# A change to a kernel

A Trainium2 kernel in raw Bass. Each change is traced through the code before it is run; then its result is given, and at the end why.

## The inputs

From the reference program:

~~~python
D_MODEL = 1024
BATCH = 1
SEQ = 256
DEPTH = 1
POOL_GROUPS = 4
POOL_WINDOWS = (2, 4, 8, 16)
POOL_GROUP_W = 128
POOL_W = POOL_GROUPS * POOL_GROUP_W
POOL_OUT_GROUP_W = D_MODEL // POOL_GROUPS
ATTN_HEADS = 16
HEAD_DIM = 64
ATTN_W = ATTN_HEADS * HEAD_DIM
Q_BLOCK = 128
N_BRANCH = 2
IN_W = POOL_W + 3 * ATTN_W + ATTN_HEADS + N_BRANCH * D_MODEL
PEER_HEADS = 8
N_KEYS = 128
N_EXPERTS = N_KEYS * N_KEYS
PEER_HALF = 128
PEER_KEY_DIM = 2 * PEER_HALF
PEER_TOPK = 16
TOK_CHUNK = 128
N_MOD = 6
EPS = 1e-6
NEG_INF = -1e30
DEPTH_2 = 2
N_A_LAYERS = DEPTH_2 // 2
N_B_LAYERS = DEPTH_2 - N_A_LAYERS
D_FF = 2816
RWKV_HEAD = 64
RWKV_HEADS = D_MODEL // RWKV_HEAD
LORA_DECAY = 64
LORA_AAA = 64
LORA_GATE = 160
RWKV_LN_EPS = 64e-5
N_SHIFT_MIX = 6
DIFF_HEAD = 64
DIFF_HEADS = D_MODEL // (2 * DIFF_HEAD)
DIFF_V_HEAD = 2 * DIFF_HEAD
NORM_EPS = 1e-6
SUBLN_EPS = 1e-5
_drawn_inputs = setup_inputs
def setup_inputs(seed=0):
    out = dict(first_inputs(seed))
    for name, value in second_inputs(seed + 1).items():
        if name != "x":
            out[name + "_2"] = value
    return out
def setup_inputs(seed=0):
    import zlib
    import numpy as np
    out = dict(_drawn_inputs(seed))
    spreads = {}
    factors = {'norm1_g': 3.675,
     'pool_scale': 4.824,
     'norm2_g': 8.656,
     'ffn_norm_2': 3.25,
     'mix_norm_2': 4.357,
     'rwkv_w1_2': 7.176,
     'rwkv_w2_2': 6.918,
     'rwkv_a0_2': 4.648,
     'rwkv_k_k_2': 64.0,
     'rwkv_k_a_2': 8.0,
     'rwkv_ln_g_2': 64.0,
     'rwkv_ln_b_2': 64.0,
     'kv_norm_2': 44.414,
     'k_norm_2': 52.389,
     'diff_q_norm_2': 64.0,
     'diff_subln_2': 64.0,
     'diff_lambda_2': 3.587}
    for name, (base, spread) in spreads.items():
        noise = np.random.default_rng([zlib.crc32(name.encode()), seed]).standard_normal(out[name].shape)
        drawn = base * np.exp(spread * noise) if base else spread * noise
        out[name] = __import__('jax').numpy.asarray(drawn.astype(out[name].dtype))
    for name, factor in factors.items():
        out[name] = (out[name] * factor).astype(out[name].dtype)
    return out
~~~

## The kernel

This version passes the check below. Parts that the changes do not touch are left out, as marked.

~~~python
import math
from contextlib import ExitStack
import concourse.bass as bass
from concourse import mybir
F32 = mybir.dt.float32
F32R = mybir.dt.float32r
U32 = mybir.dt.uint32
I32 = mybir.dt.int32
ALU = mybir.AluOpType
ACT = mybir.ActivationFunctionType
AXX = mybir.AxisListType.X
P = 128
D = 1024
T = 256
KT = D // P
TT = T // P
WRING = 3
SLOTW = 2048
CW = SLOTW // KT
EPS = 1e-6
NEG = -1e30
HEADS, DH = 16, 64
PEER_HEADS, TOPK, NKEYS = 8, 16, 128
# ... lines 24 to 49 left out
        self.engine, self.done, self.count = engine, done, 0
# ... lines 51 to 56 left out
def build_program(nc, A, out):
    ctx = ExitStack()
    with ctx:
# ... lines 60 to 62 left out
        def S(name):
            if name not in sems:
                sems[name] = ctx.enter_context(nc.semaphore(name))
            return sems[name]
# ... lines 67 to 77 left out
        ident = sb("ident", [P, P])
# ... lines 79 to 89 left out
        bank = [ctx.enter_context(nc.psum_tensor(f"bank{i}", [P, 512], F32)) for i in range(8)]
# ... lines 91 to 107 left out
        low16, low_far, up16, up_strict, up_incl = (wkv_masks[:, i, 0:DH] for i in range(5))
# ... lines 109 to 118 left out
        MOD_SLOTS, MOD_FRONT, MOD_W = 24, 8, 2 * D
# ... lines 120 to 210 left out
        def ffn_sp(sp, f):
# ... lines 212 to 214 left out
            def gu(n, i, half, r):
                if not (isinstance(n, int) and n < WRING):
                    sp.wait_ge(S("w_lo"), n - (WRING - 1))
                to = w_raw[r][:, :].rearrange("p (k g c) -> p k g c", k=4, g=2)
# ... lines 219 to 267 left out
        def fresh_products(pe, b, wh, wl, hi, lo, mode, ready, late_low=None):
            hi_ready, lo_ready = ready
            def product(part, k, w, a, first, last):
                if mode == "F":
                    lhs, rhs = w[:, k, part * P:(part + 1) * P], a[:, k, :]
                else:
                    lhs, rhs = a[:, k, part * P:(part + 1) * P], w[:, k, :]
                return pe.matmul(b[:, part * CW:(part + 1) * CW], lhs, rhs, start=first, stop=last, skip_group_check=True)
# ... lines 276 to 291 left out
        def project(pe, n, hi, lo, mode, ready=None):
# ... lines 293 to 304 left out
            for part in range(2):
                for k in range(KT):
                    for m, (wp, ap) in enumerate(((wh, hi), (wh, lo), (wl, hi))):
                        if mode == "F":
                            lhs, rhs = wp[:, k, part * P:(part + 1) * P], ap[:, k, :]
                        else:
                            lhs, rhs = ap[:, k, part * P:(part + 1) * P], wp[:, k, :]
# ... lines 312 to 318 left out
        def norm_parts(n):
            if n == 0:
                parts = [[(tt, slice(0, D))] for tt in range(TT)]
            else:
                parts = [[(tt, slice(j * CW, (j + 1) * CW)) for tt in range(TT)] for j in range(4)]
# ... lines 324 to 353 left out
        def keep_warm(pe, products, b=2):
# ... lines 355 to 378 left out
        def norm_dve(dve, n, scale):
# ... lines 380 to 382 left out
            for kp in range(4):
# ... lines 384 to 389 left out
                for k in (2 * kp, 2 * kp + 1):
                    src = bank[4 + kp][:, (k % 2) * T:(k % 2 + 1) * T]
# ... lines 392 to 483 left out
        def ffn_pe(pe, f):
            base = BASE[f"ffn{f}"]
            norm = FFN_NORM[f]
            def gate_up(n, half, r, b, ready=None):
                pe.wait_ge(S("w_lo"), n + 1)
                wh, wl = (w[r][:, :].rearrange("p (k c) -> p k c", k=4) for w in (w_hi, w_lo))
                def product(j, tt, w, a, first, last):
                    k = 4 * half + j
                    return pe.matmul(bank[b + tt][:, :], a[:, k, tt * P:(tt + 1) * P], w[:, j, :],
                                     start=first and half == 0, stop=last and half == 1, skip_group_check=True)
# ... lines 494 to 531 left out
            def step(i):
# ... lines 533 to 602 left out
        def ffn_act(act, f, hi):
# ... lines 604 to 619 left out
            def act_round(i, b):
                act.wait_ge(S("ffn_turned"), i + (FTILES * f + 1))
                act.activation(act_hi[:, :], bank[b][:, :], ACT.Copy).then_inc(S("ffn_act_hi"), 1)
            def step(i, split, b):
# ... lines 624 to 634 left out
            def residual_out(kp):
                act.wait_ge(S("x_turned"), 16 + kp + 1)
                act.activation(x_tok[:, :, kp * 2 * P:(kp + 1) * 2 * P],
                               bank[3][:, :].rearrange("p (a c) -> p a c", a=TT), ACT.Copy).then_inc(S("tok_out"), 1)
            hi.upto(base + 3)
            act.wait_ge(S("rms_row"), ROOTS.index(norm) + 1 if norm in SUMS else ROOTS.index(5) + 1)
# ... lines 641 to 661 left out
            act.activation(last_hi, bank[2][:, :], ACT.Copy).then_inc(S("ffn_act_hi"), 1)
# ... lines 663 to 671 left out
        def ffn_dve(dve, f, lo):
# ... lines 673 to 676 left out
            if norm in SUMS:
                dve.wait_ge(S("rms_root"), ROOTS.index(norm) + 1)
                dve.reciprocal(rms_column, rms_column).then_inc(S("rms_row"), 1)
                dve.wait_ge(S("rms_row"), ROOTS.index(norm) + 1)
# ... lines 681 to 695 left out
            def step(i, split, b, last=False):
# ... lines 697 to 742 left out
            if f == 0:
                dve.wait_ge(S("mix_squares"), 4 * ROOTS.index(3) + 2)
                first = mix_squares[:, 0:2, :]
                dve.tensor_tensor(first, first, mix_squares[:, 2:4, :], ALU.add).then_inc(S("square_sum"), 1)
            residual_part(2)
            residual_part(3)
        def squares_pool(pool, n):
            o = pool_order[0]
            total = square_total.rearrange("p (a t) -> p a t", a=2)
            for kp in range(1, 4):
                pool.wait_ge(S("mix_squares"), 4 * ROOTS.index(n) + kp + 1)
# ... lines 754 to 758 left out
        def rows(v):
            return v.rearrange("(k p) -> k p", p=P)
        def vector_loads(sp):
            def load(dst, src):
                sp.dma_start(dst, src).then_inc(S("params"), 16)
# ... lines 764 to 781 left out
        def bias_load(act, b):
            for g in range(4):
                c0 = b * MOD_W + g * 512
                act.dma_start(mod_bias[b][32 * g:32 * g + 32, :], A["b_mod"][0, c0:c0 + 512].partition_broadcast(32))\
                   .then_inc(S("mod_bias" if b == 0 else "late_params"), 16)
        def setup_act(act):
            act.dma_start(c_rows, rows(A["c"][0])).then_inc(S("c_loaded"), 16)
# ... lines 789 to 849 left out
        def mod_turn_pe(pe, b):
            pe.wait_ge(S("mod_dve"), MOD_DVE[f"rows{b}"])
# ... lines 852 to 859 left out
            to = bank[0] if b == 0 else mod_bank[b]
# ... lines 861 to 863 left out
        def setup_pe(pe):
            pe.wait_ge(S("consts"), CONSTS["ident"])
            pe.wait_ge(S("c_loaded"), 16)
            pe.transpose(bank[4][:, 0:KT], c_rows, ident[0:KT, 0:KT]).then_inc(S("setup_tr"), 1)
# ... lines 868 to 888 left out
        def mod_columns(dve, b, g0, count, c0):
            dve.wait_ge(S("mod_turn"), MOD_TURN[f"tr{b}"])
            src = (bank[0] if b == 0 else mod_bank[b])[:, :].rearrange("p (j q) -> p j q", q=P)
            dve.tensor_copy(modc[:, c0:c0 + 4 * count].rearrange("p (g j) -> p j g", j=4),
                            src[:, :, 32 * g0:32 * (g0 + count):32]).then_inc(S("mod_dve"), 1)
# ... lines 894 to 899 left out
        def mod_gates(dve, b):
            for i in range(2):
                dve.wait_ge(S("mod_turn"), MOD_TURN[f"gt{b}_{i}"])
                dve.tensor_copy((gt1 if b == 1 else gt2)[:, i * 512:(i + 1) * 512], bank[4 + i][:, :])\
                   .then_inc(S("mod_dve"), 1)
        def setup_dve(dve, lo):
# ... lines 906 to 908 left out
            dve.tensor_copy(c_wide, bank[4][:, 0:KT].unsqueeze(2).to_broadcast([P, KT, 32])).then_inc(S("mod_dve"), 1)
# ... lines 910 to 927 left out
        def block1_pe(pe):
# ... lines 929 to 945 left out
            def scores(p):
# ... lines 947 to 956 left out
                for qt in range(TT):
                    n_keys = P * (qt + 1)
                    for e in range(2):
                        ch = slice(DH * e, DH * (e + 1))
# ... lines 961 to 983 left out
            def values(p):
# ... lines 985 to 987 left out
                for qt, j, kt in ((0, 0, 0), (1, 1, 0), (1, 2, 1)):
                    for e in range(2):
                        h, ch = 2 * p + e, slice(DH * e, DH * (e + 1))
# ... lines 991 to 1008 left out
        def forget_softplus(act):
# ... lines 1010 to 1017 left out
            act.activation(mask_r, amask[:, :], ACT.Copy).then_inc(S("att_consts"), 1)
            act.wait_ge(S("consts"), CONSTS["ident"])
            act.activation(ident_r, ident[:, :], ACT.Copy).then_inc(S("att_consts"), 1)
# ... lines 1021 to 1023 left out
            act.activation(negf_hi[:, P:384], negf, ACT.Copy).then_inc(S("att_consts"), 1)
        def block1_gate_out(act, n):
            j = n - WIN
            if Q0 <= n < K0:
                b, free = evac_ready(act, n)
                act.activation(qT[:, 2 * j:2 * j + 2, :], b[:, :], ACT.Copy, scale=DH ** -0.5).then_inc(free, 1)
# ... lines 1030 to 1035 left out
        def block1_act(act, hi):
# ... lines 1037 to 1056 left out
            def copy_out(h):
# ... lines 1058 to 1060 left out
                act.activation(att_pT[:, h % 4, :], bank[4 + h % 2][:, 0:384], ACT.Copy).then_inc(S("att_pT"), 1)
            def y1_hi(kp):
                act.wait_ge(S("att_out"), 2 * kp + 2)
                act.activation(hh[:, 2 * kp:2 * kp + 2, :], hf[:, 2 * kp:2 * kp + 2, :], ACT.Copy).then_inc(S("y1_hi"), 1)
# ... lines 1065 to 1174 left out
        def pool_windows(dve, o):
            win = big[:, 7 * SLOTW:8 * SLOTW].rearrange("p (b g t) -> p b g t", b=2, g=4)
            src = upool
# ... lines 1178 to 1180 left out
            for level in range(4):
# ... lines 1182 to 1186 left out
                src = dst
# ... lines 1188 to 1203 left out
        def residual_gated(dve, lo, base, gate_bc):
            tmp = big[:, 0:2 * 512].rearrange("p (b a c) -> p b a c", b=2, a=TT)
            for j in range(4):
# ... lines 1207 to 1210 left out
                dve.tensor_tensor(tmp[:, j % 2], two, gate_bc[:, j * CW:(j + 1) * CW].unsqueeze(1)
                                  .to_broadcast([P, TT, CW]), ALU.mult).then_inc(free, 1)
# ... lines 1213 to 1269 left out
        def peer_pe(pe):
# ... lines 1271 to 1296 left out
            def query_piece(n, piece):
# ... lines 1298 to 1303 left out
                part, pair = divmod(piece, KT // 2)
# ... lines 1305 to 1310 left out
            for i in range(STEPS):
                unit, at = divmod(i, TOPK)
# ... lines 1313 to 1330 left out
        def keys_act(act):
            for g in range(4):
                act.wait_ge(S("keys_tr"), g + 1)
                act.activation(keysT[:, 4 * g:4 * g + 4, :], bank[4 + g][:, :], ACT.Copy).then_inc(S("keysT"), 1)
        def peer_act(act, hi):
# ... lines 1336 to 1341 left out
            def query_out(h):
# ... lines 1343 to 1345 left out
                act.activation(query[:, h % 2], b[:, :], ACT.Copy).then_inc(S("query"), 1)
# ... lines 1347 to 1367 left out
            for i in range(STEPS):
                unit, at = divmod(i, TOPK)
# ... lines 1370 to 1480 left out
        def peer_dve(dve, lo, o):
# ... lines 1482 to 1547 left out
            for i in range(STEPS):
                unit, at = divmod(i, TOPK)
# ... lines 1550 to 1553 left out
                if at == 6 and unit < UNITS:
# ... lines 1555 to 1557 left out
                if at == 10 and unit + 2 < UNITS:
                    ranking = rank_experts(dve, o, unit + 2)
                for _ in range(3):
# ... lines 1561 to 1575 left out
        RKV = BASE["rkv"]
# ... lines 1577 to 1580 left out
        rT, kkT, keyT, vT, sig, aT = fm(bigs(3)), fm(bigs(1)), fm(bigs(4)), fm(bigs(5)), fm(bigs(6)), fm(bigs(7))
# ... lines 1582 to 1589 left out
        CHUNK, CHUNKS = 64, T // 64
        chunk_mid = small[:, 0:KT * CHUNKS]
        carry = small[:, 32:32 + (CHUNKS - 1) * KT]
# ... lines 1593 to 1595 left out
        tok_bk = bigs(6).rearrange("p (b w c) -> p b w c", b=2, w=2)
        v_tok = w_raw[(RKV + 12) % WRING][:, :].rearrange("p (c n) -> p c n", c=CHUNKS)
        y_tok = hf[:, :, :].rearrange(flat)
# ... lines 1599 to 1601 left out
        spare = bigs(2).rearrange("p (m n) -> p m n", m=4)
        chain_flat = w_raw[(RKV + 13) % WRING][:, :].rearrange("p (m n) -> p m n", m=4)
        state = chain_flat[:, 3]
        def group(flat512, g):
            return flat512[:, g * T:(g + 1) * T]
        def wkv_matrices(c, g):
            t_inv, n_1, n_2, key_mix, key_out, beta_out = (group(kept[:, c % 2, m], g) for m in range(6))
            return dict(T=t_inv, N1=n_1, N2=n_2, K=key_mix, RK=key_out, RB=beta_out, D=group(spare[:, 0], g),
# ... lines 1610 to 1632 stand in the diff
                      head_rows[:, :]):
                o(pool.memset(m, 1.0))
            o.wait()
            def keep(m, pattern, base, mult, op):
                o(pool.affine_select(out=m, in_=m, compare_op=op, fill=0.0, base=base, pattern=pattern,
                                     channel_multiplier=mult))
                o.wait()
            raw_low16, raw_far, raw_up16, raw_strict, raw_incl = raw_masks
# ... lines 1641 to 1652 left out
            keep(head_rows[:, :], [[1, D // 2]], 0, -DH, ALU.is_ge)
            keep(head_rows[:, :], [[-1, D // 2]], DH - 1, DH, ALU.is_ge)
# ... lines 1655 to 1657 left out
        def lora_loads(pool):
            pool.wait_ge(S("x_ready"), XREADY[2])
            for dst, src in ((lw1, A["rwkv_w1_2"][0].rearrange("(k p) c -> p k c", p=P)),
# ... lines 1661 to 1664 left out
                pool.dma_start(dst, src).then_inc(S("lora_w"), 16)
# ... lines 1666 to 1703 left out
        def rwkv_pe(pe):
            pe.wait_ge(S("square_sum"), 2)
            for k in (0, 1, 4, 5, 6, 7):
                if k >= 4 and k % 2 == 0:
                    pe.wait_ge(S("mix_squares"), 4 * ROOTS.index(3) + k // 2 + 1)
# ... lines 1709 to 1721 left out
            for b, c0, c1 in ((6, 0, P), (7, P, LORA_G)):
                for k in range(KT):
                    mm = pe.matmul(bank[b][0:c1 - c0, 0:T], lg1[:, k, c0:c1], mixed_g[:, k, :],
                                   start=(k == 0), stop=(k == KT - 1))
            mm.then_inc(S("lora_mid"), 1)
            for m in range(3):
                pe.wait_ge(S("lora_act"), m + 1)
                for kp in range(4):
# ... lines 1730 to 1732 left out
                    for k in (2 * kp, 2 * kp + 1):
                        o_ = bank[4 + q % 2][:, (k % 2) * T:(k % 2 + 1) * T]
                        cols = slice(k * P, (k + 1) * P)
# ... lines 1736 to 1754 left out
            for kp in range(4):
                for k in (2 * kp, 2 * kp + 1):
                    for g in range(2):
                        ch = slice(g * DH, (g + 1) * DH)
                        mm = pe.matmul(bank[4 + kp][ch, (k % 2) * T:(k % 2 + 1) * T], ones[ch, 0:DH], scratch[ch, k, :],
# ... lines 1760 to 1763 left out
            for c in range(CHUNKS):
                for k in range(KT):
                    for g in range(2):
                        ch = slice(g * DH, (g + 1) * DH)
                        mm = pe.matmul(bank[c][ch, k * DH:(k + 1) * DH], vT[ch, k, c * CHUNK:(c + 1) * CHUNK],
                                       ident[ch, ch], start=True, stop=True)
                mm.then_inc(S("v_turned"), 1)
            pe.wait_ge(S("wkv_in"), 4)
            pe.wait_ge(S("v_tok"), CHUNKS)
            pe.wait_ge(S("bonus_v"), 4)
            wkv_pe(pe)
            pe.wait_ge(S("wkv_act"), wkv_count(WKV_ACT, ("chain", CHUNKS - 1, 4), 1))
            keep_warm(pe, 14)
            for c in range(CHUNKS):
# ... lines 1778 to 1785 stand in the diff
                        mm.then_inc(S("mix_turned"), 1)
            keep_warm(pe, 7)
# ... lines 1788 to 1887 stand in the diff
                    m = wkv_matrices(c, g)
                    pool.wait_ge(S("wkv_dt"), 2 * c + g + 1)
                    pool.tensor_tensor(m["T"].rearrange("p (j n) -> p j n", j=4), m["Dt"].rearrange("p (j n) -> p j n", j=4),
                                       ident64.unsqueeze(1).to_broadcast([P, 4, DH]), ALU.add).then_inc(S("wkv_t"), 1)
        def y_chunk(flat2048, c):
            return flat2048[:, c * 512:(c + 1) * 512].rearrange("p (g d) -> p g d", d=DH)
        def y_columns(stat32, c):
            return stat32[:, c * KT:(c + 1) * KT]
        def y_centre(dve, c):
            o = dve_order[0]
            dve.wait_ge(S("wkv_act"), wkv_count(WKV_ACT, ("chain", c, 4), 1))
            o(dve.tensor_reduce(y_columns(y_stat, c), y_chunk(y_tok, c), AXX, ALU.add))
# ... lines 1900 to 1902 left out
            dve.tensor_tensor(y_chunk(y_tok, c), y_chunk(y_tok, c),
                              y_columns(y_mean, c).unsqueeze(2).to_broadcast([P, KT, DH]), ALU.subtract)\
               .then_inc(S("y_centred"), 1)
        def y_square_act(act, c):
            act.wait_ge(S("y_centred"), c + 1)
            act.activation(bigs(2)[:, c * 512:(c + 1) * 512], y_tok[:, c * 512:(c + 1) * 512], ACT.Square)\
               .then_inc(S("y_square"), 1)
        def y_square_sum(dve, c):
            dve.wait_ge(S("y_square"), c + 1)
            return dve.tensor_reduce(y_columns(y_stat, c), y_chunk(bigs(2), c), AXX, ALU.add)
        def wkv_dve(dve):
            def heads(m):
# ... lines 1915 to 1956 stand in the diff
                xf_piece(act, 3, kp)
                act.activation(mix_squares[:, 2 * kp:2 * kp + 2, :], xf[:, 2 * kp:2 * kp + 2, :], ACT.Square)\
                   .then_inc(S("mix_squares"), 1)
            rms_root(act, 3)
            def mix_hi(i, position):
                act.wait_ge(S("mixed"), position - 1)
                act.wait_ge(S("slot_done"), RKV + 4 * i)
                act.activation(hh[:, :, :], mixed[(position - 1) % 2], ACT.Copy).then_inc(S("mix_hi"), 1)
            def mix_r_own(kp):
                act.wait_ge(S("norm_hf"), 8 + kp + 1)
                for k in (2 * kp, 2 * kp + 1):
                    a = act.activation(mixed[0][:, k, :], hf[:, k, :], ACT.Copy, scale=one_minus_mu[:, k:k + 1])
                a.then_inc(S("mix_own"), 1)
            def mix_r_hi(kp):
                act.wait_ge(S("mixed_r"), kp + 1)
                act.activation(hh[:, 2 * kp:2 * kp + 2, :], mixed[0][:, 2 * kp:2 * kp + 2, :], ACT.Copy)\
# ... lines 1973 to 1978 left out
            for j in range(4):
                hi.upto(RKV + j + 2)
                b, free = evac_ready(act, RKV + j)
                act.activation(rT[:, 2 * j:2 * j + 2, :], b[:, :], ACT.Copy).then_inc(free, 1)
# ... lines 1983 to 1985 left out
            act.activation(mid_a, bank[3][LORA:2 * LORA, 0:T], ACT.Copy).then_inc(S("lora_act"), 1)
# ... lines 1987 to 1990 left out
            for q in range(12):
# ... lines 1992 to 1995 left out
                for k in (2 * kp, 2 * kp + 1):
                    src = bank[4 + q % 2][:, (k % 2) * T:(k % 2 + 1) * T]
                    if m == 2:
                        a = act.activation(gate_fm[:, k, :], src, ACT.Copy)
                    else:
                        a = act.activation((sig, aT)[m][:, k, :], src, ACT.Sigmoid, bias=col(("w0", "a0")[m], k))
# ... lines 2002 to 2005 left out
            for j in range(4):
                hi.upto(RKV + 4 + j + 2)
                if j == 3:
                    act.wait_ge(S("mixed"), 5)
                    act.wait_ge(S("slot_done"), RKV + 8)
                    for kp in range(4):
                        act.activation(hh[:, 2 * kp:2 * kp + 2, :], mixed[1][:, 2 * kp:2 * kp + 2, :], ACT.Copy)\
                           .then_inc(S("mix_hi"), 1)
                b, free = evac_ready(act, RKV + 4 + j)
                act.activation(keyT[:, 2 * j:2 * j + 2, :], b[:, :], ACT.Copy)
                for k in (2 * j, 2 * j + 1):
                    src = b[:, (k % 2) * T:(k % 2 + 1) * T]
# ... lines 2018 to 2036 left out
            def values_out(j):
                b, free = evac_ready(act, RKV + 8 + j)
                act.activation(vT[:, 2 * j:2 * j + 2, :], b[:, :], ACT.Copy).then_inc(free, 1)
# ... lines 2040 to 2048 left out
            for c in range(CHUNKS):
                act.wait_ge(S("v_turned"), c + 1)
                act.activation(v_tok[:, c, :], bank[c][:, :], ACT.Copy).then_inc(S("v_tok"), 1)
# ... lines 2052 to 2066 left out
        def rwkv_dve(dve, lo, o):
# ... lines 2068 to 2085 left out
            def mix(position, m):
                to = mixed_g if position == 4 else mixed[(position - 1) % 2]
# ... lines 2088 to 2129 left out
            steps = carry.rearrange("p (c k) -> p c k", k=KT)
# ... lines 2131 to 2153 left out
            dve.tensor_tensor(keyT, keyT, growth, ALU.mult).then_inc(S("wkv_in"), 1)
            o.wait()
            dve.tensor_tensor(aT, aT, growth, ALU.mult).then_inc(S("wkv_in"), 1)
# ... lines 2157 to 2159 left out
            dve.tensor_tensor(rT, rT, hf[:, :, :], ALU.mult).then_inc(S("wkv_in"), 1)
# ... lines 2161 to 2163 left out
            dve.wait_ge(S("v_turned"), CHUNKS)
# ... lines 2165 to 2202 left out
        def head_squares_act(act, values, squares, j):
            act.wait_ge(S("head_scaled"), (0 if values is k_sh else 4) + j + 1)
# ... lines 2205 to 2284 left out
        def subln_rstd_pool(pool):
            o = pool_order[0]
            ss = o_ss.rearrange("p (a h) -> p a h", a=TT)
            for half in range(2):
# ... lines 2289 to 2292 left out
                pool.tensor_tensor(part, part, stat[:, 6:7].unsqueeze(1).to_broadcast([P, TT, 4]), ALU.pow).then_inc(S("o_ms"), 1)
        def diff_pe(pe):
# ... lines 2295 to 2314 left out
            def scores(h):
                for c in range(2):
                    if h >= 1:
                        pe.wait_ge(S("df_masked"), 2 * h - 1 + c)
                    ch = slice(DH * c, DH * (c + 1))
# ... lines 2320 to 2339 left out
            def turn_out_half(half):
                pe.wait_ge(S("mix_normed"), CHUNKS + 1 + half)
# ... lines 2342 to 2362 left out
        def diff_act(act, hi):
# ... lines 2364 to 2384 left out
            def copy_out(h):
# ... lines 2386 to 2388 left out
                act.activation(df_pT[:, h % 2, :], bank[4 + h % 2][:, 0:384], ACT.Copy).then_inc(S("att_pT"), 1)
            def outputs(h):
# ... lines 2391 to 2393 left out
                for qt in range(TT):
                    src, inv = bank[6 + h % 2][:, qt * P:(qt + 1) * P], df_inv[:, h % 3, 0, qt:qt + 1]
# ... lines 2396 to 2411 left out
        def diff_dve(dve, lo, o):
# ... lines 2413 to 2452 left out
            def combine(h):
# ... lines 2454 to 2461 left out
                for qt in range(TT):
                    s0, s1 = (df_s[:, h % 3, c, key_span(qt)] for c in range(2))
                    v = dve.scalar_tensor_tensor(out=s0, in0=s1, scalar=df_coef[:, h % 3, qt:qt + 1], in1=s0,
# ... lines 2465 to 2473 left out
            def normalise(half):
                dve.wait_ge(S("o_ms"), half + 1)
                heads = slice(4 * half, 4 * half + 4)
                dve.tensor_tensor(o4[:, :, heads, :], o4[:, :, heads, :],
                                  rstd[:, :, heads].unsqueeze(3).to_broadcast([P, TT, 4, 2 * DH]), ALU.mult)\
# ... lines 2479 to 2490 left out
        block = ctx.enter_context(nc.Block())
        @block.sync
        def _(sp):
            for name, count in PHASES:
                if name.startswith("ffn"):
                    ffn_sp(sp, int(name[3]))
                elif name == "w_in":
                    front_sp(sp)
# ... lines 2499 to 2505 stand in the diff
                cols = slice(half * 512, (half + 1) * 512)
                sp.wait_ge(S("out_ready"), part + 1)
                sp.dma_start(out[0].rearrange("(a p) d -> p a d", p=P)[:, tt, cols], out_tok[:, tt, cols])\
                  .then_inc(S("stored"), 16)
            sp.wait_ge(S("stored"), 16 * 4)
        @block.gpsimd
        def _(pool):
            setup_pool(pool)
# ... lines 2514 to 2526 left out
        def _(act):
# ... lines 2528 to 2539 left out
        def _(dve):
# ... lines 2541 to 2552 left out
        def _(pe):
# ... lines 2554 to 2582 left out
~~~

## The check

Each version is built for the chip and then run in the instruction-level simulator with its race detector on. The run must end, and the outputs must be finite and agree with the reference within bounds. A version can fail by a data race, a semaphore race, a deadlock, NaN or inf, wrong values, a read of memory that it has not written, or a refusal by the build. The simulator fills memory that was never written with NaN and refuses most reads of bytes that still belong to an earlier tile.

## Change 1, to the kernel above

~~~diff
--- before.py
+++ after.py
@@ -1610,23 +1610,27 @@
                         Dt=group(spare[:, 1], g), D2=group(spare[:, 2], g), D2t=group(spare[:, 3], g),
                         N=group(spare[:, 0], g), E=group(chain_flat[:, 0], g), x=group(chain_flat[:, 1], g),
                         u=group(chain_flat[:, 2], g), S=group(state, g))
-        PREP, CHAIN = 7, 5
-        WKV = [("prep", 0, i) for i in range(PREP)]
-        for _c in range(CHUNKS):
+        HALF = [slice(0, DH), slice(DH, P)]
+        SWAPPED = ("D", "Dt", "D2", "D2t", "T", "E", "x")
+        PREP, CHAIN = 8, 5
+        BESIDE = {1: 0, 2: 1, 3: 2, 4: 3, 6: 4}
+        TICKS = [[("prep", 0, i)] for i in range(PREP)]
+        for _c in range(CHUNKS - 1):
             for _i in range(PREP):
-                if _c + 1 < CHUNKS:
-                    WKV.append(("prep", _c + 1, _i))
-                if _i < CHAIN:
-                    WKV.append(("chain", _c, _i))
-        WKV_DVE = [(w, c, i) for w, c, i in WKV
-                   if (w == "prep" and i < 6) or (w == "chain" and (i in (2, 3) or (i == 4 and c < CHUNKS - 1)))]
-        WKV_ACT = [(w, c, i) for w, c, i in WKV
-                   if (w == "prep" and i > 0 and not (i == 4 and c == CHUNKS - 1)) or (w == "chain" and i in (0, 1, 4))]
-        def wkv_count(steps, step, g):
-            return 2 * steps.index(step) + g + 1
-        def wkv_last(steps, step, g):
-            earlier = [s for s in WKV[:WKV.index(step)] if s[0] == step[0] and s in steps]
-            return wkv_count(steps, earlier[-1], g) if earlier else 0
+                TICKS.append([("prep", _c + 1, _i)] + ([("chain", _c, BESIDE[_i])] if _i in BESIDE else []))
+        TICKS += [[("chain", CHUNKS - 1, i)] for i in range(CHAIN)]
+        TICK = {step: t for t, steps in enumerate(TICKS) for step in steps}
+        def wkv_order(wanted):
+            return [(step, g) for steps in TICKS for g in range(2) for step in steps if wanted(*step)]
+        WKV_DVE = wkv_order(lambda w, c, i: i < 7 if w == "prep" else i in (2, 3) or (i == 4 and c < CHUNKS - 1))
+        WKV_ACT = wkv_order(lambda w, c, i: i in (1, 2, 4, 6, 7) if w == "prep" else i in (0, 1, 4))
+        def wkv_count(order, step, g):
+            return order.index((step, g)) + 1
+        def wkv_last(order, step, g):
+            earlier = [(s, q) for s, q in order if q == g and s[0] == step[0] and TICK[s] < TICK[step]]
+            return wkv_count(order, *earlier[-1]) if earlier else 0
+        def wkv_done(step, g):
+            return 2 * TICK[step] + g + 1
         def masks_pool(pool):
             o = pool_order[0]
             for m in (*raw_masks, head_pick[:, :, :], half_ones[:, :],
@@ -1778,8 +1782,8 @@
                 pe.wait_ge(S("mix_normed"), c + 1)
                 for k in range(KT):
                     for g in range(2):
-                        ch, col0 = slice(g * DH, (g + 1) * DH), (k % 2) * T + c * CHUNK
-                        mm = pe.matmul(bank[4 + k // 2][ch, col0:col0 + CHUNK],
+                        ch, to, col0 = HALF[1 - g], HALF[g], (k % 2) * T + c * CHUNK
+                        mm = pe.matmul(bank[4 + k // 2][to, col0:col0 + CHUNK],
                                        y_tok[ch, c * 512 + k * DH:c * 512 + (k + 1) * DH], ident[ch, ch],
                                        start=True, stop=True)
                     if c == CHUNKS - 1 and k % 2:
@@ -1788,100 +1792,126 @@
             for n in range(BASE["rwkv_o"], BASE["rwkv_o"] + 4):
                 project(pe, n, hh, hl, "F", fresh(pe, "mix_out_hi", 0, 2, "rwkv_y") if n == BASE["rwkv_o"] else None)
         def wkv_pe(pe):
-            for step in WKV:
+            for steps in TICKS:
+                for g in range(2):
+                    straight, crossed = [], []
+                    for step in steps:
+                        if wkv_last(WKV_DVE, step, g):
+                            pe.wait_ge(S("wkv_dve"), wkv_last(WKV_DVE, step, g))
+                        if wkv_last(WKV_ACT, step, g):
+                            pe.wait_ge(S("wkv_act"), wkv_last(WKV_ACT, step, g))
+                        if step[0] == "prep" and step[2] == 3:
+                            pe.wait_ge(S("wkv_t"), 2 * step[1] + g + 1)
+                        if step[0] == "chain" and step[2] == 0:
+                            pe.wait_ge(S("wkv_act"), wkv_count(WKV_ACT, ("prep", step[1], 6), g))
+                            pe.wait_ge(S("wkv_dve"), wkv_count(WKV_DVE, ("prep", step[1], 6), g))
+                        if step[0] == "chain" and step[2] == 3:
+                            pe.wait_ge(S("wkv_act"), wkv_count(WKV_ACT, ("prep", step[1], 7), g))
+                        wkv_products(step, g, straight, crossed)
+                    for r in range(max(len(straight), len(crossed))):
+                        beside = [products[r] for products in (straight, crossed) if r < len(products)]
+                        for at in range(0, 8, 2):
+                            for product in beside:
+                                for out_, lhs, rhs, first, last in product[at:at + 2]:
+                                    mm = pe.matmul(out_, lhs, rhs, start=first, stop=last)
+                    mm.then_inc(S("wkv_mm"), 1)
+        def wkv_products(step, g, straight, crossed):
+            what, c, i = step
+            tok = slice(c * CHUNK, (c + 1) * CHUNK)
+            prep_s, prep_c, chain_s, chain_c = bank[4 * g:4 * g + 4]
+            m = wkv_matrices(c, g)
+            def tile(name, ch, j):
+                if name in ("al", "be", "ka", "rh"):
+                    return {"al": kkT, "be": aT, "ka": keyT, "rh": rT}[name][ch, 4 * g + j, tok]
+                if name == "v":
+                    return v_tok[ch, c, (4 * g + j) * DH:(4 * g + j + 1) * DH]
+                if name in ("be_tok", "ka_tok"):
+                    w = ("be_tok", "ka_tok").index(name)
+                    return tok_bk[ch, c % 2, w, (4 * g + j) * DH:(4 * g + j + 1) * DH]
+                if name == "I":
+                    return ident[ch, ch]
+                return m[name][ch, j * DH:(j + 1) * DH]
+            def product(to, side, lhs, rhs, first=True, last=True):
+                cross = to is prep_c or to is chain_c
+                parts = []
+                for j in range(4):
+                    for half in range(2):
+                        rows = HALF[1 - half if lhs in SWAPPED else half]
+                        out_rows = HALF[half if (lhs in SWAPPED) == cross else 1 - half]
+                        parts.append((to[out_rows, side * T + j * DH:side * T + (j + 1) * DH], tile(lhs, rows, j),
+                                      tile(rhs, rows, j), first, last))
+                (crossed if cross else straight).append(parts)
+            if what == "prep":
+                if i == 0:
+                    product(prep_c, 1, "be", "al")
+                    product(prep_c, 0, "al", "be")
+                    product(prep_s, 0, "ka", "al")
+                elif i == 1:
+                    product(prep_s, 0, "Dt", "D")
+                    product(prep_s, 1, "D", "Dt")
+                elif i == 2:
+                    product(prep_s, 0, "D2t", "D2")
+                    product(prep_s, 1, "D2", "D2t")
+                elif i == 3:
+                    product(prep_s, 0, "D2", "T")
+                    product(prep_s, 1, "be", "rh")
+                elif i == 4:
+                    product(prep_s, 0, "D", "T")
+                    product(prep_s, 1, "Dt", "D")
+                elif i == 5:
+                    product(prep_s, 0, "D2", "T")
+                    product(prep_s, 1, "ka", "rh")
+                elif i == 6:
+                    product(prep_c, 0, "T", "E")
+                    product(prep_c, 1, "E", "T")
+                    if c < CHUNKS - 1:
+                        product(prep_s, 0, "be", "I")
+                        product(prep_s, 1, "ka", "I")
+                else:
+                    product(prep_s, 0, "N", "N1")
+            elif i == 0:
+                product(chain_c, 0, "K", "v", True, c == 0)
+                if c:
+                    product(chain_c, 0, "al", "S", False)
+            elif i == 1:
+                product(chain_c, 0, "T", "x")
+            elif i == 2:
+                product(chain_s, 0, "N1", "u")
+            elif i == 3:
+                product(chain_s, 0, "N2", "u")
+            else:
+                product(chain_c, 0, "RB", "u", True, False)
+                product(chain_c, 0, "RK", "v", False, c == 0)
+                if c:
+                    product(chain_c, 0, "rh", "S", False)
+                if c < CHUNKS - 1:
+                    product(chain_s, 1, "be_tok", "u", True, False)
+                    product(chain_s, 1, "ka_tok", "v", False, c == 0)
+                    if c:
+                        product(chain_s, 1, "I", "S", False)
+        def wkv_act(act):
+            for step, g in WKV_ACT:
                 what, c, i = step
-                tok = slice(c * CHUNK, (c + 1) * CHUNK)
-                for g in range(2):
-                    to_act, to_dve, chain_act, chain_dve = bank[4 * g:4 * g + 4]
-                    m = wkv_matrices(c, g)
-                    if wkv_last(WKV_DVE, step, g):
-                        pe.wait_ge(S("wkv_dve"), wkv_last(WKV_DVE, step, g))
-                    if wkv_last(WKV_ACT, step, g):
-                        pe.wait_ge(S("wkv_act"), wkv_last(WKV_ACT, step, g))
-                    if what == "prep" and i == 2:
-                        pe.wait_ge(S("wkv_t"), 2 * c + g + 1)
-                    if what == "chain" and i == 3:
-                        pe.wait_ge(S("wkv_act"), wkv_count(WKV_ACT, ("prep", c, 6), g))
-                    def tiles(name):
-                        if name in ("al", "be", "ka", "rh"):
-                            src = {"al": kkT, "be": aT, "ka": keyT, "rh": rT}[name]
-                            return lambda ch, j: src[ch, 4 * g + j, tok]
-                        if name == "v":
-                            return lambda ch, j: v_tok[ch, c, (4 * g + j) * DH:(4 * g + j + 1) * DH]
-                        if name in ("be_tok", "ka_tok"):
-                            w = ("be_tok", "ka_tok").index(name)
-                            return lambda ch, j: tok_bk[ch, c % 2, w, (4 * g + j) * DH:(4 * g + j + 1) * DH]
-                        if name == "I":
-                            return lambda ch, j: ident[ch, ch]
-                        return lambda ch, j: m[name][ch, j * DH:(j + 1) * DH]
-                    def product(to, side, *terms):
-                        for j in range(4):
-                            for t, (lhs, rhs) in enumerate(terms):
-                                for half in range(2):
-                                    ch = slice(half * DH, (half + 1) * DH)
-                                    mm = pe.matmul(to[ch, side * T + j * DH:side * T + (j + 1) * DH], tiles(lhs)(ch, j),
-                                                   tiles(rhs)(ch, j), start=(t == 0), stop=(t == len(terms) - 1))
-                        return mm
-                    if (what, i) == ("prep", 0):
-                        product(to_dve, 1, ("be", "al"))
-                        product(to_dve, 0, ("al", "be"))
-                        mm = product(to_act, 0, ("ka", "al"))
-                    elif (what, i) == ("prep", 1):
-                        product(to_act, 0, ("Dt", "D"))
-                        product(to_dve, 0, ("D", "Dt"))
-                        mm = product(to_dve, 1, ("be", "rh"))
-                    elif (what, i) == ("prep", 2):
-                        product(to_act, 0, ("D2t", "D2"))
-                        product(to_dve, 0, ("D2", "D2t"))
-                        mm = product(to_dve, 1, ("D2", "T"))
-                    elif (what, i) == ("prep", 3):
-                        product(to_act, 0, ("Dt", "D"))
-                        product(to_dve, 0, ("D", "T"))
-                        mm = product(to_dve, 1, ("ka", "rh"))
-                    elif (what, i) == ("prep", 4):
-                        mm = product(to_dve, 0, ("D2", "T"))
-                        if c < CHUNKS - 1:
-                            product(to_act, 0, ("be", "I"))
-                            mm = product(to_act, 1, ("ka", "I"))
-                    elif (what, i) == ("prep", 5):
-                        product(to_act, 0, ("T", "E"))
-                        mm = product(to_dve, 0, ("E", "T"))
-                    elif (what, i) == ("prep", 6):
-                        mm = product(to_act, 0, ("N", "N1"))
-                    elif (what, i) == ("chain", 0):
-                        mm = product(chain_act, 0, ("K", "v"), *([("al", "S")] if c else []))
-                    elif (what, i) == ("chain", 1):
-                        mm = product(chain_act, 0, ("T", "x"))
-                    elif (what, i) == ("chain", 2):
-                        mm = product(chain_dve, 0, ("N1", "u"))
-                    elif (what, i) == ("chain", 3):
-                        mm = product(chain_dve, 0, ("N2", "u"))
-                    else:
-                        if c < CHUNKS - 1:
-                            product(chain_dve, 1, ("be_tok", "u"), ("ka_tok", "v"), *([("I", "S")] if c else []))
-                        mm = product(chain_act, 0, ("RB", "u"), ("RK", "v"), *([("rh", "S")] if c else []))
-                    mm.then_inc(S("wkv_mm"), 1)
-        def wkv_act(act):
-            for step in WKV_ACT:
-                what, c, i = step
-                if step == ("chain", CHUNKS - 1, 4):
+                if step == ("chain", CHUNKS - 1, 4) and g == 0:
                     for earlier in range(CHUNKS - 1):
                         y_square_act(act, earlier)
                     load_root(act)
-                for g in range(2):
-                    to_act, chain_act = bank[4 * g], bank[4 * g + 2]
-                    m = wkv_matrices(c, g)
-                    act.wait_ge(S("wkv_mm"), wkv_count(WKV, step, g))
-                    if (what, i) == ("prep", 4):
+                prep_s, prep_c, _, chain_c = bank[4 * g:4 * g + 4]
+                m = wkv_matrices(c, g)
+                act.wait_ge(S("wkv_mm"), wkv_done(step, g))
+                if (what, i) == ("prep", 6):
+                    a = act.activation(m["N"], prep_c[:, 0:T], ACT.Copy)
+                    if c < CHUNKS - 1:
                         a = act.activation(tok_bk[:, c % 2, :, g * T:(g + 1) * T],
-                                           to_act[:, :].rearrange("p (w n) -> p w n", w=2), ACT.Copy)
-                    elif what == "prep":
-                        a = act.activation(m[{1: "D2", 2: "D", 3: "D2", 5: "N", 6: "N2"}[i]], to_act[:, 0:T], ACT.Copy)
-                    elif i == 4:
-                        a = act.activation(y_tok[:, c * 512 + g * T:c * 512 + (g + 1) * T], chain_act[:, 0:T], ACT.Copy)
-                    else:
-                        a = act.activation(m["x" if i == 0 else "u"], chain_act[:, 0:T], ACT.Copy)
-                    a.then_inc(S("wkv_act"), 1)
+                                           prep_s[:, :].rearrange("p (w n) -> p w n", w=2), ACT.Copy)
+                elif what == "prep":
+                    side = 1 if i == 4 else 0
+                    a = act.activation(m[{1: "D2", 2: "D", 4: "D2", 7: "N2"}[i]], prep_s[:, side * T:(side + 1) * T], ACT.Copy)
+                elif i == 4:
+                    a = act.activation(y_tok[:, c * 512 + g * T:c * 512 + (g + 1) * T], chain_c[:, 0:T], ACT.Copy)
+                else:
+                    a = act.activation(m["x" if i == 0 else "u"], chain_c[:, 0:T], ACT.Copy)
+                a.then_inc(S("wkv_act"), 1)
         def wkv_pool(pool):
             for c in range(CHUNKS):
                 for g in range(2):
@@ -1915,42 +1945,42 @@
                 return m.rearrange("p (j n) -> p j n", j=4)
             def each(mask):
                 return mask.unsqueeze(1).to_broadcast([P, 4, DH])
-            for step in WKV_DVE:
+            for step, g in WKV_DVE:
                 what, c, i = step
-                if step == ("chain", CHUNKS - 1, 2):
+                if step == ("chain", CHUNKS - 1, 2) and g == 0:
                     y_centre(dve, 0)
                     y_centre(dve, 1)
-                if step == ("chain", CHUNKS - 1, 3):
+                if step == ("chain", CHUNKS - 1, 3) and g == 0:
                     y_centre(dve, 2)
-                for g in range(2):
-                    to_act, to_dve, _, chain_dve = bank[4 * g:4 * g + 4]
-                    first, second = to_dve[:, 0:T], to_dve[:, T:2 * T]
-                    m = wkv_matrices(c, g)
-                    dve.wait_ge(S("wkv_mm"), wkv_count(WKV, step, g))
-                    if (what, i) == ("prep", 0):
-                        dve.tensor_tensor(heads(m["Dt"]), heads(second), each(up16), ALU.mult).then_inc(S("wkv_dt"), 1)
-                        dve.tensor_tensor(heads(m["D"]), heads(first), each(low16), ALU.mult)
-                        dve.tensor_tensor(heads(m["E"]), heads(first), each(low_far), ALU.mult)
-                        v = dve.tensor_tensor(heads(m["K"]), heads(to_act[:, 0:T]), each(up_strict), ALU.mult)
-                    elif (what, i) == ("prep", 1):
-                        dve.tensor_copy(m["D2t"], first)
-                        v = dve.tensor_tensor(heads(m["RB"]), heads(second), each(up_incl), ALU.mult)
-                    elif (what, i) == ("prep", 2):
-                        dve.tensor_copy(m["Dt"], first)
-                        v = dve.tensor_tensor(m["T"], m["T"], second, ALU.add)
-                    elif (what, i) == ("prep", 3):
-                        dve.tensor_tensor(m["T"], m["T"], first, ALU.add)
-                        v = dve.tensor_tensor(heads(m["RK"]), heads(second), each(up_incl), ALU.mult)
-                    elif (what, i) == ("prep", 4):
-                        v = dve.tensor_tensor(m["T"], m["T"], first, ALU.add)
-                    elif (what, i) == ("prep", 5):
-                        v = dve.tensor_copy(m["N1"], first)
-                    elif i in (2, 3):
-                        v = dve.tensor_tensor(m["u"], m["u"], chain_dve[:, 0:T], ALU.add)
-                    else:
-                        after = carry[:, c * KT + 4 * g:c * KT + 4 * g + 4].unsqueeze(2).to_broadcast([P, 4, DH])
-                        v = dve.tensor_tensor(heads(m["S"]), heads(chain_dve[:, T:2 * T]), after, ALU.mult)
-                    v.then_inc(S("wkv_dve"), 1)
+                prep_s, prep_c, chain_s, _ = bank[4 * g:4 * g + 4]
+                s0, s1, c0, c1 = prep_s[:, 0:T], prep_s[:, T:2 * T], prep_c[:, 0:T], prep_c[:, T:2 * T]
+                m = wkv_matrices(c, g)
+                dve.wait_ge(S("wkv_mm"), wkv_done(step, g))
+                if (what, i) == ("prep", 0):
+                    dve.tensor_tensor(heads(m["Dt"]), heads(c1), each(up16), ALU.mult).then_inc(S("wkv_dt"), 1)
+                    dve.tensor_tensor(heads(m["D"]), heads(c0), each(low16), ALU.mult)
+                    dve.tensor_tensor(heads(m["E"]), heads(c0), each(low_far), ALU.mult)
+                    v = dve.tensor_tensor(heads(m["K"]), heads(s0), each(up_strict), ALU.mult)
+                elif (what, i) == ("prep", 1):
+                    v = dve.tensor_copy(m["D2t"], s1)
+                elif (what, i) == ("prep", 2):
+                    v = dve.tensor_copy(m["Dt"], s1)
+                elif (what, i) == ("prep", 3):
+                    dve.tensor_tensor(m["T"], m["T"], s0, ALU.add)
+                    v = dve.tensor_tensor(heads(m["RB"]), heads(s1), each(up_incl), ALU.mult)
+                elif (what, i) == ("prep", 4):
+                    v = dve.tensor_tensor(m["T"], m["T"], s0, ALU.add)
+                elif (what, i) == ("prep", 5):
+                    dve.tensor_tensor(m["T"], m["T"], s0, ALU.add)
+                    v = dve.tensor_tensor(heads(m["RK"]), heads(s1), each(up_incl), ALU.mult)
+                elif (what, i) == ("prep", 6):
+                    v = dve.tensor_copy(m["N1"], c1)
+                elif i in (2, 3):
+                    v = dve.tensor_tensor(m["u"], m["u"], chain_s[:, 0:T], ALU.add)
+                else:
+                    after = carry[:, c * KT + 4 * g:c * KT + 4 * g + 4].unsqueeze(2).to_broadcast([P, 4, DH])
+                    v = dve.tensor_tensor(heads(m["S"]), heads(chain_s[:, T:2 * T]), after, ALU.mult)
+                v.then_inc(S("wkv_dve"), 1)
         def rwkv_act(act, hi):
             load_root(act)
             for kp in range(4):
@@ -2499,7 +2529,7 @@
                 else:
                     for n in range(BASE[name], BASE[name] + count):
                         if n == RKV + 15:
-                            sp.wait_ge(S("wkv_mm"), 2 * len(WKV))
+                            sp.wait_ge(S("wkv_mm"), 2 * len(TICKS))
                         load_slot(sp, n, n % WRING, slot_source(n))
             for part in range(4):
                 half, tt = divmod(part, TT)
~~~

### Trace

1. The hunks in order.
 - Step tables: `PREP` 7 to 8, `WKV` replaced by `TICKS`, with new `wkv_order`, `wkv_count`, `wkv_last`, `wkv_done`, and the `SWAPPED` names.
 - `rwkv_pe` turn: reads `y_tok` rows `HALF[1 - g]`, writes bank 4 + k//2 rows `HALF[g]`.
 - `wkv_pe`: issues each tick's products in interleaved rounds; banks 4g..4g+3 become prep_s, prep_c, chain_s, chain_c; semaphore `wkv_mm`.
 - `wkv_act`, `wkv_dve`: new bank halves and per-(step, g) counts.
 - `sp` wait: `wkv_mm` reaches `2 * len(TICKS)`.

2. Counts. With `CHUNKS` = 4 there are 8 + 3·8 + 5 = 37 ticks, each with g = 0, 1 and one `mm.then_inc(S("wkv_mm"), 1)`, so 74 in all. `wkv_done` is 2·tick + g + 1: tick 0 gives 1 and 2, tick 9 (prep 1 of chunk 1 beside chain 0 of chunk 0) gives 19 and 20, tick 36 gives 73 and 74. The `sp` wait is 74. The Trainium skill's TensorE page states that matmuls complete in program order, so the increment on the last matmul covers the whole tick. The counts agree.

3. Does any wait point forward? PE takes `TICK[s] < TICK[step]` only, with q == g, from the list in which DVE or ACT itself increments. Chain 0 of chunk 0 at tick 9 also waits for prep 6 of chunk 0, tick 6. Chain 3 waits for ACT prep 7, an earlier tick. DVE and ACT wait for `wkv_done` of their own tick. On the last chunk DVE waits in `y_centre(dve, 0)` for ACT's chain 4 of chunk 0, long before; ACT waits for three `y_centred`, which DVE gives before its chain 3 of chunk 3. Every printed wait has an earlier producer, so no cycle appears.

4. Partition halves. Unswapped operands have rows = half; in a straight bank the output is the same half, in a crossed bank the other. Swapped operands have rows = 1 − half and a straight output in 1 − half, a crossed output in half. Prep 0 puts D, Dt, E in prep_c, hence swapped; K in prep_s, unswapped. Preps 1 to 5 keep D, D2, T swapped in prep_s. Prep 6 multiplies T and E into prep_c, giving unswapped N and N1. Chain 0 gives swapped x, chain 1 unswapped u, chain 4 swapped y in chain_c and unswapped S in chain_s. The turn hunk reads `HALF[1 - g]`, which undoes y. lhs and rhs share a half in every pair, so the layout holds. Each row tile reaches its own half of a bank, so different row tiles do not meet in one bank and quadrant.

5. Lifetimes. N and D both lie in `spare[:, 0]`: N is written at prep 6 after D's last read at prep 4, and the next D follows `wkv_mm` for the next prep 0, which follows prep 7's read of N. `E` is rewritten at the next prep 0, after prep 6 read it. `tok_bk` and `kept` alternate by c % 2; chain 4 of chunk c shares a tick with prep 6 of c + 1, which fills the other parity. `T` comes from Pool under `wkv_dt`, and prep 3 waits for `wkv_t`. S is written after chain 4's matmuls, and chain 0 of the next chunk waits for that DVE count through `wkv_last`. No unordered SBUF write is found.

6. Do ACT and DVE meet in one bank? At prep 1 ACT copies `prep_s[:, 0:T]` and DVE copies `s1` of the same bank, both released by the same `wkv_done`. Preps 2, 4 and 6 (in prep_c) do likewise. The old code kept ACT's and DVE's reads of one prep step in separate banks. The bytes are disjoint and both are reads; the skill's PSUM page nevertheless counts read against read as a collision on the chip. Whether the race detector raises on it is not settled by any printed line. This remains a possible B.

7. Accumulation. The old `product(to, side, *terms)` had j outside t: for each j, the first term with start, the rest without, then the next j. The new one makes one list per term, and issue runs
 `for r in range(max(len(straight), len(crossed))):` outside `for at in range(0, 8, 2):`.
 So a round covers all four j of one term before the next term begins. Does a later start disturb an earlier j?

8. Run chain 4 of chunk 0, g = 0, bank 3 (chain_c). The crossed list beside prep 6 is: (T, E) and (E, T) in prep_c, then `product(chain_c, 0, "RB", "u", True, False)`, then `product(chain_c, 0, "RK", "v", False, c == 0)`. The RB round issues start=True into columns 0–63, 64–127, 128–191, 192–255, each for both row halves. The PSUM page says that a start clears the written bits of the whole 2 KiB bank on the quadrants written, not merely of its own columns. After j = 3 only columns 192–255 have bits set on each half; columns 0–191 have data with clear bits.

9. The RK round has start=False. At j = 0, 1, 2 the bits are clear, so RK·v overwrites RB·u; at j = 3 it adds. Three of four heads in each half lose the u term in `y_tok`. No other matmul sets bits on chain_c in between: the rounds' straight partners write prep_s and chain_s. The same page describes exactly this loss, without an error on the chip.

10. The state takes the same fault: `product(chain_s, 1, "be_tok", "u", True, False)` then `ka_tok, v` drops be_tok·u for j = 0..2. In chunk 1, chain 0 runs K·v with start over all j and then al·S overwrites K·v for j = 0..2. At its chain 4 the first unstarted term overwrites and sets the bits, so the third term adds properly; only the first is lost. The middle and last chunks repeat this.

11. Could a check speak before the values? Other code passes `skip_group_check=True`, whereas this matmul does not, and several groups now stand open in one bank half. How that check treats it is not printed, so a refusal (H) is possible but unproved. Single-term products in preps 0 to 7 are unharmed, since clearing bits leaves data.

12. Weighed: the lost first terms are certain on every schedule and alter y and S in most heads while staying finite; no later printed step restores them. The shared ACT/DVE banks and the group check are possibilities only. The forecast is wrong values.

Verdict before the run: it gives wrong values (chance of passing: 6 in 100).

### Result

The version failed with a data race.

~~~text
PsumBankConflict: PSUM bank conflict (core 0): Activation READ(bank0) and the earlier DVE READ(bank0) both use PSUM bank 0, partitions 0-31, and nothing orders them: the earlier instruction is DVE instruction #1242 and engine Activation is only synchronized with DVE instructions through #1237.
Prior Instruction I-7227 : DVE TensorCopy wait:S[wkv_mm]>=3 out=[dt.float32@big_set+5632:[[16384, 128], [1, 256]]] in=[dt.float32@bank0_set+256:[[512, 128], [1, 256]]]  update:S[wkv_dve]++1
Current Instruction I-4254 : ACT Activation wait:S[wkv_mm]>=3 out=[dt.float32@big_set+5120:[[16384, 128], [1, 256]]] in=[dt.float32@bank0_set:[[512, 128], [1, 256]], 0, 1, 0] func=ActivationFunctionType.Copy  update:S[wkv_act]++1
~~~

## Trying a fix

Trace step 6 found the race. At prep 1, chunk 0, g = 0, DVE copies `s1` (`bank0_set+256`) and Activation copies columns 0 to 255 of the same bank, both after `wkv_mm>=3`; #1242 is unordered. Preps 2, 4 and 6 repeat it. Steps 8 to 10 hold a second fault, mended too.

~~~diff
--- before.py
+++ after.py
@@ -1811,5 +1811,5 @@
                     for r in range(max(len(straight), len(crossed))):
                         beside = [products[r] for products in (straight, crossed) if r < len(products)]
-                        for at in range(0, 8, 2):
+                        for at in range(0, max(len(product) for product in beside), 2):
                             for product in beside:
                                 for out_, lhs, rhs, first, last in product[at:at + 2]:
@@ -1832,13 +1832,15 @@
                     return ident[ch, ch]
                 return m[name][ch, j * DH:(j + 1) * DH]
-            def product(to, side, lhs, rhs, first=True, last=True):
+            def product(to, side, *names):
                 cross = to is prep_c or to is chain_c
+                terms = list(zip(names[::2], names[1::2]))
                 parts = []
                 for j in range(4):
-                    for half in range(2):
-                        rows = HALF[1 - half if lhs in SWAPPED else half]
-                        out_rows = HALF[half if (lhs in SWAPPED) == cross else 1 - half]
-                        parts.append((to[out_rows, side * T + j * DH:side * T + (j + 1) * DH], tile(lhs, rows, j),
-                                      tile(rhs, rows, j), first, last))
+                    for t, (lhs, rhs) in enumerate(terms):
+                        for half in range(2):
+                            rows = HALF[1 - half if lhs in SWAPPED else half]
+                            out_rows = HALF[half if (lhs in SWAPPED) == cross else 1 - half]
+                            parts.append((to[out_rows, side * T + j * DH:side * T + (j + 1) * DH], tile(lhs, rows, j),
+                                          tile(rhs, rows, j), t == 0, t == len(terms) - 1))
                 (crossed if cross else straight).append(parts)
             if what == "prep":
@@ -1871,7 +1873,5 @@
                     product(prep_s, 0, "N", "N1")
             elif i == 0:
-                product(chain_c, 0, "K", "v", True, c == 0)
-                if c:
-                    product(chain_c, 0, "al", "S", False)
+                product(chain_c, 0, "K", "v", *(("al", "S") if c else ()))
             elif i == 1:
                 product(chain_c, 0, "T", "x")
@@ -1881,13 +1881,7 @@
                 product(chain_s, 0, "N2", "u")
             else:
-                product(chain_c, 0, "RB", "u", True, False)
-                product(chain_c, 0, "RK", "v", False, c == 0)
-                if c:
-                    product(chain_c, 0, "rh", "S", False)
+                product(chain_c, 0, "RB", "u", "RK", "v", *(("rh", "S") if c else ()))
                 if c < CHUNKS - 1:
-                    product(chain_s, 1, "be_tok", "u", True, False)
-                    product(chain_s, 1, "ka_tok", "v", False, c == 0)
-                    if c:
-                        product(chain_s, 1, "I", "S", False)
+                    product(chain_s, 1, "be_tok", "u", "ka_tok", "v", *(("I", "S") if c else ()))
         def wkv_act(act):
             for step, g in WKV_ACT:
@@ -1900,4 +1894,6 @@
                 m = wkv_matrices(c, g)
                 act.wait_ge(S("wkv_mm"), wkv_done(step, g))
+                if what == "prep" and i < 7:
+                    act.wait_ge(S("wkv_dve"), wkv_count(WKV_DVE, step, g))
                 if (what, i) == ("prep", 6):
                     a = act.activation(m["N"], prep_c[:, 0:T], ACT.Copy)
~~~

Activation now reads each shared prep bank after the DVE increment for the same step and half, and PE already waits for both before writing it again. DVE needs nothing later from Activation in preps, so no cycle appears. All terms of one j finish before the next start, keeping the sums while straight and crossed products still interleave. Counts and space stay. The remaining risk is a swapped-half or hazard fault in left-out lines. Chance of passing: 83 in 100.

The patched version failed with a data race.

~~~text
RaceCondition: Single-core race (core 0)
WRITE(big) without proper synchronization with prior op READ(big) which is Pool instruction #574, but this WRITE is only synchronized with Pool instructions through #566.
Prior Instruction I-2642 :  PL TensorTensor wait:S[wkv_dt]>=1 out=[dt.float32@aux_set:[[6400, 128], [1, 256]]] in=[dt.float32@big_set+4608:[[16384, 128], [1, 256]], dt.float32@wkv_masks_set+64:[[640, 128], [0, 4], [1, 64]]] op=AluOpType.add  update:S[wkv_t]++1
Current Instruction I-7263 : DVE TensorCopy wait:S[wkv_mm]>=5 out=[dt.float32@big_set+4608:[[16384, 128], [1, 256]]] in=[dt.float32@bank0_set+256:[[512, 128], [1, 256]]]  update:S[wkv_dve]++1
~~~

### A second try, on top of the first

The first fault is gone: this run gets past the prep 1 copy of bank 0, and a race that fault hid now shows. The earlier line is Pool's `wkv_t` add for chunk 0, g = 0, which reads `m["Dt"]` at big_set+4608 after `wkv_dt>=1`. The current line is DVE's copy at `wkv_mm>=5`, which is 2·2 + 0 + 1, so prep 2, and rewrites the same `Dt`. The old PE code waited for `wkv_t` at its second step index 2, so the matmuls that release this copy followed Pool's read. The change moved that wait to `step[2] == 3`, where T is first read, leaving prep 2 free to overwrite `Dt`. The wait has to stand before prep 2's increment; PE's later issue order then still covers prep 3.

~~~diff
--- before.py
+++ after.py
@@ -1801,5 +1801,5 @@
                         if wkv_last(WKV_ACT, step, g):
                             pe.wait_ge(S("wkv_act"), wkv_last(WKV_ACT, step, g))
-                        if step[0] == "prep" and step[2] == 3:
+                        if step[0] == "prep" and step[2] == 2:
                             pe.wait_ge(S("wkv_t"), 2 * step[1] + g + 1)
                         if step[0] == "chain" and step[2] == 0:
~~~

PE waits for count 2c + g + 1 of `wkv_t` before prep 2, so the DVE copy released by that tick follows Pool's read, for every chunk and half. Pool needs only `wkv_dt` from prep 0, two ticks earlier, so no cycle forms. T at prep 3 stays covered, and no count changes. `E`, `D`, `D2` and `D2t` have no Pool reader. Some risk remains in left-out lines and in the values. Chance of passing: 85 in 100.

The patched version passed the check.

The runs confirm that the bank conflict is gone and that the `wkv_t` wait at prep 2 orders Pool's read; the patched version was not run on a chip. Both races are cured. No run tested the regrouped accumulation terms alone. Activation gives up its overlap with DVE at preps 1, 2, 4 and 6, and at prep 6 its `prep_s` copy waits too, though DVE reads only `prep_c`. For the second race PE's wait need not stand before prep 2's increment, as the second try says: DVE could itself wait for `wkv_t` before it rewrites `Dt`, with PE's wait left at prep 3. The first try placed the remaining hazard risk in left-out lines, but the race that followed lay in printed ones: the `Dt` read in `wkv_pool`, PE's moved wait and DVE's copy at prep 2.

## Why change 1 failed

The bank rule is in the message, and the skill's PSUM page agrees: two engines may not use one bank and quadrant unordered, reads included. Before the change, `to_act` and `to_dve` kept the two engines' reads of a prep step in separate banks. The second rule is write after read: a buffer may be rewritten only after its last reader, and PE's wait for `wkv_t` at prep 2 supplied that order.

A chip would not be safe either: the skill page measured ScalarE read with VectorE read raising `PSUM_COLLISION`, mostly with wrong data. This kernel was not run there.

The trace in hindsight. Step 6 found the exact pair at prep 1 and the others, then left it "a possible B". Nothing but PE's shared increments stood between the two engines, so the pair is unordered on every schedule. It stands at tick 1. Step 12 ranked it below a loss first arising at chain 4 of chunk 0, tick 14.

Step 5's "No unordered SBUF write is found" is false: the second run stopped at exactly such a write, of `Dt`. The step checked that `T` waits for Pool, but not what Pool itself reads.

Steps 7 to 10 hold by the skill page: a start at each j clears bits for the earlier j, so the next term overwrites three of four. No run showed this loss, since the first try mended it together with the bank conflict. The patched version issues all terms of one j before the next j starts.

To carry over. When a change packs two products into one PSUM bank, list which engine reads each half after the shared wait; two engines that use the same bank and quadrant with nothing to order them conflict even when both only read. When a wait moves to a later step, recheck every buffer rewritten in between.
